# A change to a kernel

A Trainium2 kernel in raw Bass. Each change is traced through the code before it is run; then its result is given, and at the end why.

## The inputs

From the reference program:

~~~python
D_MODEL = 1024
BATCH = 1
SEQ = 512
DEPTH = 2
EXPAND = 2
D_INNER = EXPAND * D_MODEL
HEAD_DIM = 64
ROPE_THETA = 500000.0
ROPE_DIM = HEAD_DIM // 4
BLOCK = 128
EPS = 1e-6
DA_WIDTH = D_INNER // 2
DA_VDIM = 2 * HEAD_DIM
DA_HEADS = DA_WIDTH // DA_VDIM
HG_WIDTH = D_INNER - DA_WIDTH
HG_EXPAND = 128
HG_HEADS = HG_WIDTH // HG_EXPAND
HG_CHUNK = 64
SW_HEADS = D_INNER // HEAD_DIM
SW_KV_HEADS = SW_HEADS // 8
SW_WINDOW = 128
N_EVEN = (DEPTH + 1) // 2
N_ODD = DEPTH // 2
EVEN_SIZES = (DA_WIDTH, DA_WIDTH, DA_WIDTH, DA_WIDTH,
              HG_WIDTH, HG_WIDTH, HG_WIDTH, HG_WIDTH, HG_WIDTH)
ODD_SIZES = (D_INNER, SW_KV_HEADS * HEAD_DIM, SW_KV_HEADS * HEAD_DIM, D_INNER)
EVEN_IN = sum(EVEN_SIZES)
ODD_IN = sum(ODD_SIZES)
kernel_name = "hybrid_diffattn_hgrn2_swa_encoder"
_drawn_inputs = setup_inputs
def setup_inputs(seed: int = 0) -> dict:
    key = jax.random.key(seed)
    ks = jax.random.split(key, 16)
    f32 = jnp.float32
    nrm = lambda k, shp, sc: jax.random.normal(k, shp, f32) * sc
    return {
        "x": nrm(ks[0], (BATCH, SEQ, D_MODEL), 1.0),
        "norm_even": 1.0 + nrm(ks[1], (N_EVEN, D_MODEL), 0.02),
        "w_in_even": nrm(ks[2], (N_EVEN, D_MODEL, EVEN_IN), D_MODEL ** -0.5),
        "lambda_qk": nrm(ks[3], (N_EVEN, 4, HEAD_DIM), 0.1),
        "subln_w": 1.0 + nrm(ks[4], (N_EVEN, DA_VDIM), 0.02),
        "hgrn_norm_w": 1.0 + nrm(ks[5], (N_EVEN, HG_EXPAND), 0.02),
        "hgrn_lb_logits": nrm(ks[6], (2, N_EVEN, HG_WIDTH), 0.5),
        "w_out_even": nrm(ks[7], (N_EVEN, D_INNER, D_MODEL), D_INNER ** -0.5),
        "norm_odd": 1.0 + nrm(ks[8], (N_ODD, D_MODEL), 0.02),
        "w_in_odd": nrm(ks[9], (N_ODD, D_MODEL, ODD_IN), D_MODEL ** -0.5),
        "sink_logits": nrm(ks[10], (N_ODD, SW_HEADS), 0.5),
        "w_out_odd": nrm(ks[11], (N_ODD, D_INNER, D_MODEL), D_INNER ** -0.5),
        "final_norm": 1.0 + nrm(ks[12], (D_MODEL,), 0.02),
    }
def setup_inputs(seed=0):
    import zlib
    import numpy as np
    out = dict(_drawn_inputs(seed))
    spreads = {}
    factors = {'norm_even': 3.165,
     'lambda_qk': 8.0,
     'subln_w': 8.0,
     'hgrn_norm_w': 6.455,
     'norm_odd': 8.0,
     'sink_logits': 8.0,
     'final_norm': 2.893}
    for name, (base, spread) in spreads.items():
        noise = np.random.default_rng([zlib.crc32(name.encode()), seed]).standard_normal(out[name].shape)
        drawn = base * np.exp(spread * noise) if base else spread * noise
        out[name] = __import__('jax').numpy.asarray(drawn.astype(out[name].dtype))
    for name, factor in factors.items():
        out[name] = (out[name] * factor).astype(out[name].dtype)
    return out
~~~

## The kernel

This version passes the check below. Parts that the changes do not touch are left out, as marked.

~~~python
from contextlib import ExitStack
import numpy as np
import concourse.bass as bass
from concourse import mybir
ALU = mybir.AluOpType
ACT = mybir.ActivationFunctionType
AX_X = mybir.AxisListType.X
F32 = mybir.dt.float32
F32R = mybir.dt.float32r
BF16 = mybir.dt.bfloat16
U8 = mybir.dt.uint8
P = 128
SEQ = 512
DM = 1024
# ... lines 15 to 30 left out
EXP_LOG = "natural_log_exp_and_others"
# ... lines 32 to 34 left out
    def __init__(self, sem, per=0, lead=0, unit=1):
        self.sem, self.per, self.lead, self.unit = sem, per, lead, unit
    def at(self, h, n):
        return self.unit * (self.lead + self.per * h + n)
# ... lines 39 to 55 left out
        sem = lambda s: Count(ctx.enter_context(nc.semaphore(f"{name}_{s}")))
        self.squared, self.added, self.summed = map(sem, ("squared", "added", "summed"))
# ... lines 58 to 80 left out
class Unscaled:
    def __init__(self, nc, ctx, name, xT, w, hH, hL):
        sem = lambda s: Count(ctx.enter_context(nc.semaphore(f"{name}_{s}")))
        self.high, self.low = map(sem, ("high", "low"))
        self.xT, self.w, self.hH, self.hL = xT, w, hH, hL
    def split_high(self, act, k, of=None):
        of = self.xT[:, k] if of is None else of
        act.activation(self.hH[:, k], of, ACT.Copy, scale=self.w[:, k:k + 1]).then_inc(self.high.sem, 1)
    def split_low(self, dve, k, of=None):
        of = self.xT[:, k] if of is None else of
        dve.wait_ge(self.high.sem, self.high.at(0, k + 1))
        dve.scalar_tensor_tensor(out=self.hL[:, k], in0=of, scalar=self.w[:, k:k + 1],
                                 in1=self.hH[:, k].bitcast(F32), op0=ALU.mult,
                                 op1=ALU.subtract).then_inc(self.low.sem, 1)
class Handover:
    def __init__(self, nc, ctx, xT, wn, ones, eps, rstd):
# ... lines 97 to 106 left out
        self.third_high, self.third_low = (Count(ctx.enter_context(nc.semaphore(f"third_weights_{part}")))
                                           for part in ("high", "low"))
    def project(self, pe, w_hi, w_lo, bank, tiles):
        for k in tiles:
            pe.wait_ge(self.raw.low.sem, self.raw.low.at(0, k + 1))
# ... lines 112 to 114 left out
def even_layer(nc, w_raw, w_hi, w_lo, wn, rstd, xT, eye, ones, rope, eps, x, w_in, w_out, norm, lam, subln, hgw,
               rope_d, levels_d, eye_d, w_in_next, norm_next, over):
    with ExitStack() as ctx:
        sb = lambda name, shape, dt=F32: ctx.enter_context(nc.sbuf_tensor(name, shape, dt))
        sem = lambda name, *a, **k: Count(ctx.enter_context(nc.semaphore(name)), *a, **k)
# ... lines 120 to 161 left out
        S = [Bank(nc, ctx, "score0", 10, 0), Bank(nc, ctx, "score1", 10, 0)]
# ... lines 163 to 183 left out
        summed = sem("decays_summed", 2 * NC)
# ... lines 185 to 206 left out
        SECTION = {1: 5, 2: 6, 3: 7, 4: 4, 5: 8, 6: 3, 7: 0, 8: 1, 9: 2}
# ... lines 208 to 244 left out
        def _(sp):
            def load_x(a, i):
                part = x[2 * a * P:2 * (a + 1) * P, 2 * i * P:2 * (i + 1) * P].rearrange("(t p) d -> p t d", p=P)
                sp.dma_start(x_tiles[a][:, :, 2 * i * P:2 * (i + 1) * P], part).then_inc(x_landed[i].sem, DMA)
            def load_half(first, count):
                part, col = slice(first, first + 4), SECTION[7] * DM
                sp.dma_start(w_raw[0][:, part], w_cols[:, part, col:col + P]).then_inc(count.sem, DMA)
# ... lines 252 to 278 left out
            def move_q(h):
# ... lines 280 to 283 left out
                for c in range(2):
                    for part in range(2):
                        sp.dma_start(qs[HD * part:HD * part + HD, c, :].bitcast(F32),
                                     parts[HD * c:HD * c + HD, part, :].bitcast(F32)).then_inc(q_moved.sem, DMA)
# ... lines 288 to 313 left out
            def iteration(h, first, last):
# ... lines 315 to 317 left out
                if not last:
# ... lines 319 to 323 left out
                if not last:
# ... lines 325 to 341 left out
        def _(pe):
            pe.sem_inc(O.full.sem, 1)
            pe.sem_inc(W.full.sem, 1)
            def turn_x(k):
# ... lines 346 to 349 left out
                if k == 6:
                    pe.wait_ge(raw.low.sem, raw.low.at(0, 1))
# ... lines 352 to 363 left out
            def proj(h, n, first=0, end=KT):
                bank, use = bank_of(n)
                if n == -2 and first == 0:
                    pe.wait_ge(half_low.sem, half_low.at(0, 1))
                elif first == 0 or n == -2 and first <= 4 < end:
                    pe.wait_ge(w_low.sem, w_low.at(h, n))
                if first == 0:
                    if bank.free.due(h, use - 1):
                        pe.wait_ge(bank.free.sem, bank.free.at(h, use - 1))
                s = (n + 2) % 3
                for k in range(first, end):
                    if n == -2:
                        pe.wait_ge(raw.low.sem, raw.low.at(0, k + 1))
                    mm = split_product(pe, bank[:], w_hi[s][:, k], w_lo[s][:, k], hH[:, k], hL[:, k],
                                       k == 0, k == KT - 1)
                if end == KT:
                    mm.then_inc(bank.full.sem, 1)
# ... lines 381 to 519 left out
            def iteration(h, first, last):
# ... lines 521 to 546 left out
                if last:
# ... lines 548 to 618 left out
        def _(act):
            for i in range(2):
                part = x[2 * P:4 * P, 2 * i * P:2 * (i + 1) * P].rearrange("(t p) d -> p t d", p=P)
                act.dma_start(x_tiles[1][:, :, 2 * i * P:2 * (i + 1) * P], part).then_inc(x_landed[i].sem, DMA)
                if i == 0:
                    act.dma_start(eye[:], eye_d).then_inc(eye_landed.sem, DMA)
            act.preload_act_table_set(EXP_LOG)
            def keep_first_x():
                act.wait_ge(x_turned.sem, x_turned.at(0, 1))
                act.wait_ge(raw.low.sem, raw.low.at(0, 1))
                act.activation(xT[:, 0], XB[0][:], ACT.Copy).then_inc(x_kept[0].sem, 1)
            def keep_last_x(k):
                act.wait_ge(raw.low.sem, raw.low.at(0, KT))
# ... lines 632 to 635 left out
            def high(h, n):
                s = (n + 2) % 3
                act.wait_ge(w_in_sem[s].sem, w_in_sem[s].at(h, (n + 2) // 3))
                bank, use = bank_of(n - 3)
                if bank.full.due(h, use):
                    act.wait_ge(bank.full.sem, bank.full.at(h, use))
                act.activation(w_hi[s][:], w_raw[s][:], ACT.Copy).then_inc(w_high.sem, 1)
            def high_out(h, m):
# ... lines 644 to 646 left out
                elif O.full.due(h, 5):
# ... lines 648 to 711 left out
            def silu(h, n, into):
                bank, use = bank_of(n)
                act.wait_ge(bank.free.sem, bank.free.at(h, use))
                act.activation(into[:], into[:], ACT.Silu).then_inc(opened.sem, 1)
# ... lines 716 to 768 left out
            high(0, -1)
# ... lines 770 to 774 left out
            high(0, 0)
            rms.root(act, T)
            high(0, 1)
            act.wait_ge(lam_steps.sem, lam_steps.at(0, 2))
            act.activation(lam_e, lam_e, ACT.Exp).then_inc(lam_steps.sem, 1)
            high(0, 2)
# ... lines 781 to 784 left out
            def iteration(h, first, last, second=False):
                high(h, 3)
                soften(h, 0)
                high(h, 4)
# ... lines 789 to 798 left out
                high(h, 5)
# ... lines 800 to 805 left out
                high(h, 6)
# ... lines 807 to 809 left out
                high(h, 7)
# ... lines 811 to 817 left out
                if not first:
                    weigh_second(h, 3)
                    high(h, 8)
                silu(h, 4, query)
                silu(h, 5, gate_h)
# ... lines 823 to 827 left out
                if last:
# ... lines 829 to 831 left out
                silu(h, 6, gate_a)
                act.preload_act_table_set(EXP_LOG)
                if not first and not last:
                    keep_mix(h, 3)
                    keep_turned(h, 0)
                if not first and not last:
                    high_out(h, 0)
                if last:
                    end_of_last(h)
                    return
                if not first:
                    high(h, 9)
# ... lines 844 to 849 left out
                if first:
                    high(h, 8)
                root(h, 7, 2)
                if first:
                    high_out(h, 0)
                    high(h, 9)
# ... lines 856 to 859 left out
                high(h, 10)
                near_decays(h, 4)
                high(h, 11)
# ... lines 863 to 897 left out
        def _(dve):
# ... lines 899 to 948 left out
            def maxima(h, t):
                for c in range(2):
                    i = 2 * t + c
                    if t == 0 and S[c].free.due(h, -2):
                        dve.wait_ge(S[c].free.sem, S[c].free.at(h, -2))
                    dve.wait_ge(S[c].full.sem, S[c].full.at(h, t + 1))
                    dve.tensor_reduce(neg_max[:, i:i + 1], S[c][:], AX_X, ALU.max,
                                      negate=True).then_inc(neg_peak.sem, 1)
# ... lines 957 to 959 left out
            def weigh(h, t):
                b = weight[:, 2 * t + 1:2 * t + 2]
                dve.wait_ge(S[0].free.sem, S[0].free.at(h, t + 1))
                dve.wait_ge(S[1].free.sem, S[1].free.at(h, t + 1))
                if mixing.due(h, 4 * t):
                    dve.wait_ge(mixing.sem, mixing.at(h, 4 * t))
                dve.reciprocal(weight[:, 2 * t:2 * t + 2], row_sum[:, 2 * t:2 * t + 2]).then_inc(mixing.sem, 1)
                dve.wait_ge(mixing.sem, mixing.at(h, 4 * t + 1))
                dve.tensor_tensor(b, b, lam_t, ALU.mult).then_inc(mixing.sem, 1)
# ... lines 969 to 989 left out
            def gate_and_split(h, m):
# ... lines 991 to 999 left out
                elif final(h) and m == 0:
                    dve.wait_ge(PB[2].full.sem, PB[2].full.at(h, 2))
                elif O.full.due(h, -1 if m else 5):
# ... lines 1003 to 1006 left out
            def rotate(h, n):
                bank, use = bank_of(n)
                i = 0 if n == 7 else 5
                dve.wait_ge(bank.full.sem, bank.full.at(h, use))
                if roped.due(h, i):
                    dve.wait_ge(roped.sem, roped.at(h, i))
                dve.tensor_tensor(turned[:, 0], bank[:], rope[:, 0], ALU.mult).then_inc(roped.sem, 1)
                dve.stream_shuffle(turned[:, 1], bank[:], SWAP).then_inc(bank.free.sem, 1)
                dve.wait_ge(bank.free.sem, bank.free.at(h, use))
                dve.tensor_tensor(turned[:, 1], turned[:, 1], rope[:, 1], ALU.mult).then_inc(roped.sem, 1)
                dve.wait_ge(roped.sem, roped.at(h, i + 2))
                dve.tensor_tensor(turned[:, 0], turned[:, 0], turned[:, 1], ALU.add).then_inc(roped.sem, 1)
                dve.wait_ge(roped.sem, roped.at(h, i + 3))
                moved, count = (k_moved, 0) if n == 7 else (q_moved, 4)
                if moved.due(h, count):
                    dve.wait_ge(moved.sem, moved.at(h, count))
                if n == 7:
                    dve.tensor_scalar(parts[:, 0], turned[:, 0], SCALE, None, ALU.mult).then_inc(roped.sem, 1)
                    dve.wait_ge(roped.sem, roped.at(h, i + 4))
                    dve.scalar_tensor_tensor(out=parts[:, 1], in0=turned[:, 0], scalar=SCALE,
                                             in1=parts[:, 0].bitcast(F32), op0=ALU.mult,
                                             op1=ALU.subtract).then_inc(roped.sem, 1)
                else:
                    dve.tensor_copy(parts[:, 0], turned[:, 0]).then_inc(roped.sem, 1)
                    dve.wait_ge(roped.sem, roped.at(h, i + 4))
                    dve.tensor_tensor(parts[:, 1], turned[:, 0], parts[:, 0].bitcast(F32),
                                      ALU.subtract).then_inc(roped.sem, 1)
# ... lines 1034 to 1100 left out
            def low(h, n):
                s = (n + 2) % 3
                dve.wait_ge(w_high.sem, w_high.at(h, n))
                dve.tensor_tensor(w_lo[s][:], w_raw[s][:], w_hi[s][:].bitcast(F32),
                                  ALU.subtract).then_inc(w_low.sem, 1)
# ... lines 1106 to 1136 left out
            low(0, -1)
# ... lines 1138 to 1141 left out
            low(0, 0)
            first_lambda()
            scale_rope()
            rotate(-1, 7)
            low(0, 1)
            rotate(-1, 8)
            scale_vt(0, 0, 0)
            low(0, 2)
            last_lambda()
            scale(0, 1, keys[:, 0])
            def iteration(h, first, last, second=False):
                low(h, 3)
                gates(h, 0)
                scale(h, 2, keys[:, 1])
                low(h, 4)
                if second:
                    square_lows(h, 1)
                if first or second:
                    maxima(h, 0)
                gates(h, 1)
                if not first and not second:
                    maxima(h, 0)
                    square_lows(h, 1)
                weigh(h, 0)
                scale_vt(h, 3, 1 if first else 0)
                mixes(h, 0)
                if not first:
                    low(h, 5)
                maxima(h, 1)
                if first:
                    low(h, 5)
# ... lines 1173 to 1175 left out
                weigh(h, 1)
                both_keys(h)
                mixes(h, 1)
                low(h, 6)
                shift_keys(h)
                maxima(h, 2)
                far_differences(h)
                weigh(h, 2)
                maxima(h, 3)
                mixes(h, 2)
                if not first:
                    add_out(h, range(0, 2))
                    weigh(h, 3)
                scale(h, 4, query[:])
                scale(h, 5, gate_h[:])
                if first:
                    weigh(h, 3)
                if first:
                    low(h, 7)
# ... lines 1195 to 1197 left out
                if not first:
                    low(h, 7)
                    low(h, 8)
# ... lines 1201 to 1205 left out
                if last:
# ... lines 1207 to 1217 left out
                if not first:
                    low(h, 9)
# ... lines 1220 to 1226 left out
                if first:
                    low(h, 8)
                    low_out(h, 0)
                    low(h, 9)
# ... lines 1231 to 1237 left out
                if first:
# ... lines 1239 to 1241 left out
                    low(h, 10)
                    rotate(h, 7)
                    place_level(h, 3)
                    near_scale(h, 5)
                    low(h, 11)
# ... lines 1247 to 1249 left out
                    rotate(h, 8)
                else:
                    rotate(h, 7)
                    low(h, 10)
# ... lines 1254 to 1258 left out
                    low(h, 11)
                    rotate(h, 8)
# ... lines 1261 to 1314 left out
def odd_layer(nc, w_raw, w_hi, w_lo, rstd, xT, eye, rope, eps, w_in, w_out, norm_out, sink_d, band_d, out, over):
    with ExitStack() as ctx:
        sb = lambda name, shape, dt=F32: ctx.enter_context(nc.sbuf_tensor(name, shape, dt))
        sem = lambda name, *a, **k: Count(ctx.enter_context(nc.semaphore(name)), *a, **k)
# ... lines 1319 to 1331 left out
        summed = sb("summed", [P, SEQ])
# ... lines 1333 to 1349 left out
        S = [Bank(nc, ctx, f"odd_score{a}", 8) for a in range(2)]
# ... lines 1351 to 1367 left out
        swap, added = sem("halves_swapped", 8), sem("halves_added", 4)
        opened = sem("gate_opened", 2)
        spread_out = sem("weights_spread", 2)
        scaled_y, y_high, y_low = sem("odd_y_scaled", 2), sem("odd_y_high", 2), sem("odd_y_low", 2)
# ... lines 1372 to 1409 left out
        def turn_of(half, steady):
            return 3 * half + 1 if steady else 6
        block = ctx.enter_context(nc.Block())
        @block.sync
        def _(sp):
# ... lines 1415 to 1458 left out
            def iteration(h, zeroth, last):
                for n in (4,) if zeroth else (3, 4):
                    if last:
# ... lines 1462 to 1468 left out
                if not last:
# ... lines 1470 to 1492 left out
        def _(pe):
            def proj(h, n, first=0, end=KT):
                bank, use = bank_of(h, n)
                if first == 0:
                    if n == -3:
                        pe.wait_ge(over.third_low.sem, over.third_low.at(0, 1))
                    else:
                        pe.wait_ge(w_low.sem, w_low.at(h, n))
                    if bank.free.due(h, use - 1):
                        pe.wait_ge(bank.free.sem, bank.free.at(h, use - 1))
                s = slot(n)
                for k in range(first, end):
                    mm = split_product(pe, bank[:], w_hi[s][:, k], w_lo[s][:, k], hH[:, k], hL[:, k],
                                       k == 0, k == KT - 1)
                if end == KT:
                    mm.then_inc(bank.full.sem, through(h, n))
            def scores(h, half, t):
# ... lines 1510 to 1512 left out
                for a in range(2):
# ... lines 1514 to 1516 left out
                    for part in range(2):
                        keys = ks[:, bass.ds((2 * key_head(h, half) + part) * SEQ + lo * P, n * P)]
                        mm = pe.matmul(at, query, keys, start=part == 0, stop=part == 1)
# ... lines 1520 to 1530 left out
            def values(h, half, t, group):
# ... lines 1532 to 1537 left out
                for j in range(n):
                    value = v[:, lo + j, 2 * half + group].rearrange("p i f -> p (i f)")
                    for part in range(2):
                        mm = pe.matmul(at, value, probsT[:, part, j].rearrange("p a q -> p (a q)"),
                                       start=j == 0 and part == 0, stop=j == n - 1 and part == 1)
                if t % 2 == 1:
                    mm.then_inc(O.full.sem, 1)
            def turn_weight(h_before, before, use):
                if W.free.due(h_before + before, use - 1):
                    pe.wait_ge(W.free.sem, W.free.at(h_before + before, use - 1))
                pe.wait_ge(spread_out.sem, spread_out.at(h_before, before + 1))
                for t in range(NC):
                    mm = pe.transpose(W[:, t * P:(t + 1) * P], spread[:, 2 * t:2 * t + 2].rearrange("p a f -> p (a f)"),
                                      eye[:])
                mm.then_inc(W.full.sem, 1)
            def out_tile(h, j):
                bank, use = tile_bank(j)
                pe.wait_ge(y_low.sem, y_low.at(h, 0))
                pe.wait_ge(o_low.sem, o_low.at(h, 0))
                pe.wait_ge(bank.free.sem, bank.free.at(h, use - 1))
                for m in range(2):
                    mm = split_product(pe, bank[:], o_hi[:, m, j * P:(j + 1) * P], o_lo[:, m, j * P:(j + 1) * P],
                                       y[:, m, 0], y[:, m, 1], m == 0, m == 1)
                mm.then_inc(bank.full.sem, 1)
            def turn_values(g):
                pe.wait_ge(PB[1].free.sem, PB[1].free.at(0, g - 2))
                if v_kept.due(0, g):
                    pe.wait_ge(v_kept.sem, v_kept.at(0, g))
                for c in range(NC):
                    mm = pe.transpose(T[0][:, c * P:(c + 1) * P], vt[:, c * P:(c + 1) * P], eye[:])
                mm.then_inc(v_turned.sem, 1)
            def first_head():
                proj(0, -3)
                turn_values(0)
                proj(0, -2)
                proj(0, -1)
                turn_values(1)
                proj(0, 0, 0, 3)
                pe.wait_ge(k_moved.sem, k_moved.at(0, 4))
                scores(0, 0, 0)
                proj(0, 0, 3)
                pe.wait_ge(v_kept.sem, v_kept.at(0, 2))
                turns(0, 0, 0)
                scores(0, 0, 1)
                proj(0, 1, 0, 4)
                values(0, 0, 0, 0)
                turns(0, 0, 1)
                scores(0, 0, 2)
                proj(0, 1, 4)
# ... lines 1587 to 1595 stand in the diff
                proj(0, 2, 7)
                proj(0, 3, 0, 2)
                values(0, 0, 3, 0)
                turns(0, 1, 0)
                scores(0, 1, 1)
                turn_weight(0, 0, turn_of(1, False))
                proj(0, 3, 2)
                values(0, 1, 0, 0)
                turns(0, 1, 1)
                scores(0, 1, 2)
                proj(0, 4, 0, 4)
                values(0, 1, 1, 0)
                turns(0, 1, 2)
                scores(0, 1, 3)
                proj(0, 4, 4)
                values(0, 1, 2, 0)
            def half_step(h, half, group, group_before, last):
                n = 1 if half == 0 else 3
                before, h_before = 1 - half, (h if half else h - 1)
                turns(h_before, before, 3)
                scores(h, half, 0)
                proj(h, n, 0, 4)
                values(h_before, before, 3, group if half else group_before)
                proj(h, n, 4, 8)
                turns(h, half, 0)
                scores(h, half, 1)
                turn_weight(h_before, before, turn_of(half, True))
                proj(h, n + 1, 0, 4)
                values(h, half, 0, group)
                proj(h, n + 1, 4, 8)
                turns(h, half, 1)
                scores(h, half, 2)
                out_tile(h, 4 * half)
                values(h, half, 1, group)
                out_tile(h, 4 * half + 1)
                turns(h, half, 2)
                scores(h, half, 3)
                out_tile(h, 4 * half + 2)
                values(h, half, 2, group)
                out_tile(h, 4 * half + 3)
            def iteration(h, group, group_before, last=False):
                half_step(h, 0, group, group_before, last)
                if not last:
                    half_step(h, 1, group, group_before, last)
            def late_tile(j, bank, use):
                h = HEADS - 1
# ... lines 1642 to 1671 left out
            def last_values(t):
# ... lines 1673 to 1678 left out
                for j in range(n):
                    value = v[:, lo + j, 3].rearrange("p i f -> p (i f)")
                    for part in range(2):
                        mm = pe.matmul(at, value, probsT[:, part, j].rearrange("p a q -> p (a q)"),
                                       start=j == 0 and part == 0, stop=j == n - 1 and part == 1)
# ... lines 1684 to 1706 left out
            iteration(HEADS - 1, 1, 1, last=True)
# ... lines 1708 to 1754 left out
        def _(act):
            def high(h, n):
                s = slot(n)
                act.wait_ge(w_in_sem[s].sem, w_in_sem[s].at(h, (n + 2) // SLOTS))
                if n != 1:
                    bank, use = bank_of(h, n - (SLOTS if n > 1 else 3))
                    act.wait_ge(bank.full.sem, bank.full.at(h, use))
                act.activation(w_hi[s][:], w_raw[s][:], ACT.Copy).then_inc(w_high.sem, 1)
# ... lines 1763 to 1773 left out
                                   accum_out=row_sum[:, i:i + 1]).then_inc(softened[a].sem, 1)
            def high_turn(h, half, t):
                _, n = window(t)
                for a in range(2):
                    act.wait_ge(T[a].full.sem, T[a].full.at(h, tile_use(half, t)))
                    act.activation(probsT[:, 0, 0:n, a], chunked(T[a][:, 0:n * P]),
                                   ACT.Copy).then_inc(probs_high[a].sem, 1)
            def spread_weight(h, half):
                act.wait_ge(weighed.sem, weighed.at(h, 2 * half + 2))
                act.activation(spread[:], weight[:, 8 * half:8 * half + 8].unsqueeze(2).broadcast_to([P, 2 * NC, HD]),
                               ACT.Copy).then_inc(spread_out.sem, 1)
            def swap_halves(h, half, i):
                act.wait_ge(O.full.sem, O.full.at(h, 2 * half + i + 1))
                by_head = O[:].rearrange("p (t a q) -> p t a q", t=2, a=2)
                act.activation(swapped[0:HD, 0:2], by_head[HD:P, :, 0], ACT.Copy).then_inc(swap.sem, 1)
                act.activation(swapped[HD:P, 0:2], by_head[0:HD, :, 1], ACT.Copy).then_inc(swap.sem, 1)
            def high_y(h, half):
                act.wait_ge(scaled_y.sem, scaled_y.at(h, half + 1))
                act.wait_ge(W.full.sem, W.full.at(h, 6))
                act.activation(y[:, half, 0], gated[:, half], ACT.Copy).then_inc(y_high.sem, 1)
            def exp_sink(h, half):
                act.wait_ge(sink_shift.sem, sink_shift.at(h, half + 1))
                at = weight[:, 8 * half:8 * half + 8]
                act.activation(at, at, ACT.Exp).then_inc(sink_exp.sem, 1)
            def silu(h, n, half):
                bank, use = bank_of(h, n)
                act.wait_ge(bank.free.sem, bank.free.at(h, use))
                act.activation(gate[:, half], gate[:, half], ACT.Silu).then_inc(opened.sem, 1)
            def keep_values(g):
                act.wait_ge(v_turned.sem, v_turned.at(0, g + 1))
                act.activation(v[:, :, 2 * g:2 * g + 2, 0], T[0][:].rearrange("p (c e f) -> p c e f", e=2, f=HD),
                               ACT.Copy).then_inc(v_high.sem, 1)
            high(0, -2)
            high(0, -1)
            high(0, 0)
            keep_values(0)
            high(0, 1)
            keep_values(1)
            def half_step(h, half, zeroth, last):
                before, h_before = 1 - half, (h if half else h - 1)
                first, outs = zeroth and not half, not zeroth and not half
                if not first:
                    high_turn(h_before, before, 3)
                if outs:
                    high_y(h - 1, 0)
                    high_out(h - 1, 0)
# ... lines 1820 to 1839 stand in the diff
                else:
                    high(h, 6)
                if outs:
# ... lines 1843 to 1848 stand in the diff
                exp_sink(h, half)
            def iteration(h, zeroth, last):
                half_step(h, 0, zeroth, last)
                if not last:
                    half_step(h, 1, zeroth, last)
            def high_first_y():
                act.wait_ge(scaled_y.sem, scaled_y.at(HEADS - 1, 1))
                act.wait_ge(q_moved.sem, q_moved.at(HEADS - 1, 4))
                act.activation(parts[:, 0], gated[:, 0], ACT.Copy).then_inc(y_high.sem, 1)
            def swap_last():
                act.wait_ge(PB[1].full.sem, PB[1].full.at(HEADS - 1, 2))
                act.wait_ge(O.free.sem, O.free.at(HEADS - 1, 3))
                by_head = PB[1][:].rearrange("p (t a q) -> p t a q", t=2, a=2)
                act.activation(swapped[0:HD, 0:2], by_head[HD:P, :, 0], ACT.Copy).then_inc(swap.sem, 1)
                act.activation(swapped[HD:P, 0:2], by_head[0:HD, :, 1], ACT.Copy).then_inc(swap.sem, 1)
            def exp_pair_sink(p):
                act.wait_ge(pair_shift.sem, pair_shift.at(0, p + 1))
                at = weight[:, 8 + 4 * p:12 + 4 * p]
                act.activation(at, at, ACT.Exp).then_inc(pair_exp.sem, 1)
            def spread_pair(p):
                act.wait_ge(pair_weighed.sem, pair_weighed.at(0, 2 * p + 2))
                act.wait_ge(W.full.sem, W.full.at(HEADS - 1, 5))
                of = weight[:, 8 + 4 * p:12 + 4 * p].unsqueeze(2).broadcast_to([P, NC, HD])
                act.activation(spread[:, 4 * p:4 * p + 4], of, ACT.Copy).then_inc(pair_spread.sem, 1)
            def high_pair(p):
                act.wait_ge(W.free.sem, W.free.at(HEADS - 1, 7 + p))
                act.wait_ge(W.full.sem, W.full.at(HEADS - 1, 6))
                act.activation(y[:, 1, 0, pair(p)], gated[:, 1, pair(p)], ACT.Copy).then_inc(pair_high.sem, 1)
            def square_rows(p, ats):
                for n, (t, i) in ats:
                    act.wait_ge(row_turned[p].sem, row_turned[p].at(0, n))
                    act.activation(ks[:, (2 * t + i) * SEQ:(2 * t + i + 1) * SEQ], ROWS[t, i][0][:], ACT.Square,
                                   accum_out=row_squares[:, t, i:i + 1]).then_inc(row_squared[p].sem, 1)
            def root_rows(p):
                at = row_rstd[:, 2 * p:2 * p + 2]
                act.wait_ge(row_rooted[p].sem, row_rooted[p].at(0, 1))
                act.activation(at, at, ACT.Ln, bias=eps, scale=1.0 / DM).then_inc(row_rooted[p].sem, 1)
                act.wait_ge(row_rooted[p].sem, row_rooted[p].at(0, 2))
                act.activation(at, at, ACT.Exp, scale=-0.5).then_inc(row_rooted[p].sem, 1)
            def scale_weighted(t, i, n):
                at = rows[t][:, i * SEQ:(i + 1) * SEQ]
                act.wait_ge(row_rooted[t // 2].sem, row_rooted[t // 2].at(0, 3))
                act.wait_ge(row_weighted.sem, row_weighted.at(0, n))
                act.activation(at, at, ACT.Copy, scale=row_rstd[:, t:t + 1]).then_inc(kept_scalar.sem, 1)
            iteration(0, True, False)
            with act.Fori(1, HEADS - 1) as h:
                iteration(h, False, False)
            iteration(HEADS - 1, False, True)
            silu(HEADS - 1, 2, 1)
            act.preload_act_table_set(EXP_LOG)
# ... lines 1899 to 1929 left out
        def _(dve):
# ... lines 1931 to 1940 left out
            def scale_gate(h, n, half, weight_use=None):
                bank, use = bank_of(h, n)
                dve.wait_ge(bank.full.sem, bank.full.at(h, use))
                if weight_use is not None:
                    dve.wait_ge(W.free.sem, W.free.at(h, weight_use))
                dve.tensor_tensor(gate[:, half], bank[:], rstd[:], ALU.mult).then_inc(bank.free.sem, through(h, n))
            ROTATED = {-5: -15, -3: -10, -1: -5, 0: 0, 1: 0, 3: 5}
            def rotate(h, n):
                bank, use = bank_of(h, n)
                i = ROTATED[n]
                dve.wait_ge(bank.full.sem, bank.full.at(h, use))
                if roped.due(h, i):
                    dve.wait_ge(roped.sem, roped.at(h, i))
                dve.tensor_tensor(turned[:, 0], bank[:], rope[:, 0], ALU.mult).then_inc(roped.sem, 1)
                dve.stream_shuffle(turned[:, 1], bank[:], SWAP).then_inc(bank.free.sem, through(h, n))
                dve.wait_ge(bank.free.sem, bank.free.at(h, use))
                dve.tensor_tensor(turned[:, 1], turned[:, 1], rope[:, 1], ALU.mult).then_inc(roped.sem, 1)
                dve.wait_ge(roped.sem, roped.at(h, i + 2))
                dve.tensor_tensor(turned[:, 0], turned[:, 0], turned[:, 1], ALU.add).then_inc(roped.sem, 1)
            def part(h, n):
                i = ROTATED[n]
                dve.wait_ge(roped.sem, roped.at(h, i + 3))
                if n in (-3, 0):
                    dve.wait_ge(k_moved.sem, k_moved.at(0, 4 if n else 8))
                elif n == -1:
                    dve.wait_ge(q_moved.sem, q_moved.at(0, 0))
                elif n > 0:
                    dve.wait_ge(q_moved.sem, q_moved.at(h, 4 * (n // 2)))
                dve.tensor_copy(parts[:, 0], turned[:, 0]).then_inc(roped.sem, 1)
                dve.wait_ge(roped.sem, roped.at(h, i + 4))
                dve.tensor_tensor(parts[:, 1], turned[:, 0], parts[:, 0].bitcast(F32),
                                  ALU.subtract).then_inc(roped.sem, 1)
# ... lines 1973 to 1976 left out
            def maxima(h, half, t):
                lo, n = window(t)
                i, at = 8 * half + 2 * t, (lo - t + 1) * P
                if t == 0:
                    take_sinks(h, half)
                    dve.wait_ge(lowered.sem, lowered.at(h, half + 1))
                for a in range(2):
                    dve.wait_ge(S[a].full.sem, S[a].full.at(h, tile_use(half, t)))
                    if T[a].full.due(h, tile_use(half, t) - 2):
                        dve.wait_ge(T[a].full.sem, T[a].full.at(h, tile_use(half, t) - 2))
                    dve.sem_inc(mask_go.sem, 1)
                    dve.tensor_tensor_reduce(out=probs[:, t % 2, a, 0:n * P], in0=S[a][:, 0:n * P],
                                             in1=band[:, at:at + n * P], scale=-SCALE, scalar=lowest[:, half, a:a + 1],
                                             op0=ALU.add, op1=ALU.min,
                                             accum_out=neg_max[:, i + a:i + a + 1]).then_inc(S[a].free.sem, 1)
            def low_turn(h, half, t):
                _, n = window(t)
                for a in range(2):
                    dve.wait_ge(probs_high[a].sem, probs_high[a].at(h, tile_use(half, t)))
                    dve.tensor_tensor(probsT[:, 1, 0:n, a], chunked(T[a][:, 0:n * P]),
                                      probsT[:, 0, 0:n, a].bitcast(F32), ALU.subtract).then_inc(T[a].free.sem, 1)
# ... lines 1998 to 2001 left out
            def shift_sink(h, half):
                for a in range(2):
                    dve.wait_ge(S[a].free.sem, S[a].free.at(h, tile_use(half, NC - 1)))
                sinks = sink[:, bass.ds(2 * KT * half + 2 * h, 2)].unsqueeze(1).broadcast_to([P, NC, 2])
                by_tile = lambda ap: ap[:, 8 * half:8 * half + 8].rearrange("p (t a) -> p t a", a=2)
                dve.tensor_tensor(by_tile(weight), by_tile(neg_max), sinks, ALU.add).then_inc(sink_shift.sem, 1)
            def weigh(h, half):
                at = slice(8 * half, 8 * half + 8)
                dve.wait_ge(sink_exp.sem, sink_exp.at(h, half + 1))
                for a in range(2):
                    dve.wait_ge(softened[a].sem, softened[a].at(h, tile_use(half, NC - 1)))
                dve.tensor_tensor(weight[:, at], weight[:, at], row_sum[:, at], ALU.add).then_inc(weighed.sem, 1)
                dve.wait_ge(weighed.sem, weighed.at(h, 2 * half + 1))
                dve.reciprocal(weight[:, at], weight[:, at]).then_inc(weighed.sem, 1)
            def add_halves(h, half, i):
                dve.wait_ge(swap.sem, swap.at(h, 4 * half + 2 * i + 2))
                by_head = O[:].rearrange("p (t a q) -> p t a q", t=2, a=2)
                to = chunked(summed[:])[:, 2 * i:2 * i + 2]
                dve.tensor_tensor(to[0:HD], by_head[0:HD, :, 0], swapped[0:HD, 0:2],
                                  ALU.add).then_inc(added.sem, 1)
                dve.tensor_tensor(to[HD:P], by_head[HD:P, :, 1], swapped[HD:P, 0:2],
                                  ALU.add).then_inc(O.free.sem, 1)
            def apply_weight(h, before, use):
                dve.wait_ge(W.full.sem, W.full.at(h, use))
                dve.tensor_tensor(gated[:, before], W[:], gate[:, before], ALU.mult).then_inc(W.free.sem, 1)
            def scale_y(h_before, before, h, use):
                dve.wait_ge(W.free.sem, W.free.at(h, use))
                dve.wait_ge(added.sem, added.at(h_before, 2 * before + 2))
                dve.wait_ge(O.free.sem, O.free.at(h_before, 2 * before + 2))
                dve.tensor_tensor(gated[:, before], gated[:, before], summed[:], ALU.mult).then_inc(scaled_y.sem, 1)
# ... lines 2032 to 2035 left out
            def add_out(h, j):
                bank, use = tile_bank(j)
                dve.wait_ge(bank.full.sem, bank.full.at(h, use))
                dve.wait_ge(bank.free.sem, bank.free.at(h, use - 1))
                dve.tensor_tensor(xT[:, j], xT[:, j], bank[:], ALU.add).then_inc(bank.free.sem, 1)
            def low(h, n):
                s = slot(n)
                dve.wait_ge(w_high.sem, w_high.at(h, n))
                dve.tensor_tensor(w_lo[s][:], w_raw[s][:], w_hi[s][:].bitcast(F32),
                                  ALU.subtract).then_inc(w_low.sem, 1)
            def low_out(h, m):
                dve.wait_ge(o_high.sem, o_high.at(h, m + 1))
                dve.tensor_tensor(o_lo[:, m], o_raw[:, m], o_hi[:, m].bitcast(F32),
                                  ALU.subtract).then_inc(o_low.sem, 1)
            dve.wait_ge(over.rms.rooted.sem, over.rms.rooted.at(0, 1))
            take_values(0)
            scale_rope()
            low(0, -2)
            rotate(0, -5)
            part(0, -5)
            low(0, -1)
            dve.wait_ge(landed.sem, landed.at(0, 2))
            dve.tensor_scalar(neg_sink[:], sink[:], -1.0, None, ALU.mult).then_inc(ready.sem, 1)
            dve.wait_ge(ready.sem, ready.at(0, 1))
            rotate(0, -3)
            keep_values(0)
            part(0, -3)
            take_values(1)
            low(0, 0)
            low(0, 1)
            def half_step(h, half, zeroth, last):
                before, h_before = 1 - half, (h if half else h - 1)
                first, use = zeroth and not half, turn_of(half, not zeroth)
                out = lambda j: zeroth or add_out(h, 4 * half + j)
                if not first:
                    low_turn(h_before, before, 3)
                maxima(h, half, 0)
                if first:
                    keep_values(1)
                    rotate(0, -1)
                if not first:
                    weigh(h_before, before)
                if half:
                    low(h, 4)
                elif not first:
# ... lines 2081 to 2088 stand in the diff
                    low(h, 5)
                low_turn(h, half, 0)
                maxima(h, half, 1)
                if first:
                    part(0, -1)
                    rotate(0, 0)
                else:
                    apply_weight(h, before, use)
                    scale_y(h_before, before, h, use)
                if not zeroth:
                    rotate(h, 2 * half + 1)
                    part(h, 2 * half + 1)
                if not half and not first:
                    low_y(h - 1, 1)
                low_turn(h, half, 1)
                maxima(h, half, 2)
# ... lines 2105 to 2114 stand in the diff
                if last:
                    low(h, 3)
                if not zeroth:
                    scale_gate(h, 2 * half + 2, 1 - half, use)
                add_halves(h, half, 0)
                out(1)
                if not zeroth:
                    low_turn(h, half, 2)
                    maxima(h, half, 3)
                out(2)
                shift_sink(h, half)
                if last:
                    low(h, 4)
                elif not half:
                    low(h, 3)
                else:
# ... lines 2131 to 2142 stand in the diff
                dve.tensor_tensor(xT[:, j], xT[:, j], bank[:], ALU.add).then_inc(bank.free.sem, 1)
            def low_first_y():
                dve.wait_ge(y_high.sem, y_high.at(HEADS - 1, 1))
                dve.tensor_tensor(parts[:, 1], gated[:, 0], parts[:, 0].bitcast(F32),
                                  ALU.subtract).then_inc(y_low.sem, 1)
            def add_last_halves():
                dve.wait_ge(swap.sem, swap.at(HEADS - 1, 8))
                by_head = PB[1][:].rearrange("p (t a q) -> p t a q", t=2, a=2)
                to = chunked(summed[:])[:, 2:4]
                dve.tensor_tensor(to[0:HD], by_head[0:HD, :, 0], swapped[0:HD, 0:2],
                                  ALU.add).then_inc(added.sem, 1)
                dve.tensor_tensor(to[HD:P], by_head[HD:P, :, 1], swapped[HD:P, 0:2],
                                  ALU.add).then_inc(PB[1].free.sem, 1)
            def shift_pair_sink(p):
                for a in range(2):
                    dve.wait_ge(S[a].free.sem, S[a].free.at(HEADS - 1, tile_use(1, 2 * p + 1)))
                sinks = sink[:, 2 * KT + 2 * (HEADS - 1):2 * KT + 2 * HEADS].unsqueeze(1).broadcast_to([P, 2, 2])
                by_tile = lambda ap: ap[:, 8 + 4 * p:12 + 4 * p].rearrange("p (t a) -> p t a", a=2)
                dve.tensor_tensor(by_tile(weight), by_tile(neg_max), sinks, ALU.add).then_inc(pair_shift.sem, 1)
            def weigh_pair(p):
                at = slice(8 + 4 * p, 12 + 4 * p)
                dve.wait_ge(pair_exp.sem, pair_exp.at(0, p + 1))
                for a in range(2):
                    dve.wait_ge(softened[a].sem, softened[a].at(HEADS - 1, tile_use(1, 2 * p + 1)))
                dve.tensor_tensor(weight[:, at], weight[:, at], row_sum[:, at], ALU.add).then_inc(pair_weighed.sem, 1)
                dve.wait_ge(pair_weighed.sem, pair_weighed.at(0, 2 * p + 1))
                dve.reciprocal(weight[:, at], weight[:, at]).then_inc(pair_weighed.sem, 1)
            def gate_pair(p):
                dve.wait_ge(PB[1].free.sem, PB[1].free.at(HEADS - 1, 1))
                dve.wait_ge(added.sem, added.at(HEADS - 1, 2 + p + 1))
                if p:
                    dve.wait_ge(PB[1].free.sem, PB[1].free.at(HEADS - 1, 2))
                else:
                    dve.wait_ge(O.free.sem, O.free.at(HEADS - 1, 3))
                dve.tensor_tensor(gated[:, 1, pair(p)], gate[:, 1, pair(p)], summed[:, pair(p)],
                                  ALU.mult).then_inc(pair_gated.sem, 1)
            def weight_pair(p):
                dve.wait_ge(W.full.sem, W.full.at(HEADS - 1, 7 + p))
                dve.wait_ge(pair_gated.sem, pair_gated.at(0, p + 1))
                dve.tensor_tensor(gated[:, 1, pair(p)], gated[:, 1, pair(p)], W[:, pair(p)],
                                  ALU.mult).then_inc(W.free.sem, 1)
            def low_pair(p):
                dve.wait_ge(pair_high.sem, pair_high.at(0, p + 1))
                dve.tensor_tensor(y[:, 1, 1, pair(p)], gated[:, 1, pair(p)], y[:, 1, 0, pair(p)].bitcast(F32),
                                  ALU.subtract).then_inc(pair_low.sem, 1)
            def add_two(p, j):
# ... lines 2189 to 2216 left out
            maxima(HEADS - 1, 1, 0)
            weigh(HEADS - 1, 0)
            low_turn(HEADS - 1, 0, 3)
            add_late(4, W, 4)
            add_late(5, PB[0], 4)
            add_halves(HEADS - 1, 0, 1)
            low_turn(HEADS - 1, 1, 0)
            maxima(HEADS - 1, 1, 1)
            shift_pair_sink(0)
            apply_weight(HEADS - 1, 0, 5)
            scale_y(HEADS - 1, 0, HEADS - 1, 5)
            low_first_y()
            low_turn(HEADS - 1, 1, 1)
            maxima(HEADS - 1, 1, 2)
# ... lines 2231 to 2233 left out
            maxima(HEADS - 1, 1, 3)
            shift_pair_sink(1)
            low_turn(HEADS - 1, 1, 2)
            add_halves(HEADS - 1, 1, 0)
            gate_pair(0)
            low_turn(HEADS - 1, 1, 3)
# ... lines 2240 to 2268 left out
def hybrid_encoder(nc, x, norm_even, w_in_even, lambda_qk, subln_w, hgrn_norm_w, w_out_even, norm_odd, w_in_odd,
                   sink_logits, w_out_odd, final_norm, rope_d, levels_d, eye_d, band_d, out):
    with ExitStack() as ctx:
# ... lines 2272 to 2277 left out
        w_hi, w_lo = ([sb(f"w_{part}{i}", [P, KT, P], F32R) for i in range(3)] for part in ("hi", "lo"))
# ... lines 2279 to 2326 left out
~~~

## The check

Each version is built for the chip and then run in the instruction-level simulator with its race detector on. The run must end, and the outputs must be finite and agree with the reference within bounds. A version can fail by a data race, a semaphore race, a deadlock, NaN or inf, wrong values, a read of memory that it has not written, or a refusal by the build. The simulator fills memory that was never written with NaN and refuses most reads of bytes that still belong to an earlier tile. The race detector takes semaphore waits and drains, with what follows from them, as order. Queue order serves between TensorE's matmuls and transposes, except in the row-tile case below; on another engine it does not order a compute instruction's write after an earlier compute instruction's read, whatever the distance. It also counts as data races, when nothing orders them, two engines on one PSUM bank and 32-partition quadrant, reads included; two matmuls from different row tiles of one tiling mode into one bank and quadrant; and two Pool instructions in which different Q7 cores both read or both write the same 16 partitions, the cores being counted from each operand's start partition. A wait on an engine's compute instruction covers its earlier compute instructions. Most reads of SBUF or PSUM bytes last written under another tensor's name are refused, padding included.

## Change 1, to the kernel above

~~~diff
--- before.py
+++ after.py
@@ -1587,9 +1587,9 @@
                 values(0, 0, 1, 0)
                 turns(0, 0, 2)
                 scores(0, 0, 3)
-                proj(0, 2, 0, 5)
+                proj(0, 2, 0, 6)
                 values(0, 0, 2, 0)
-                proj(0, 2, 5, 7)
+                proj(0, 2, 6, 7)
                 turns(0, 0, 3)
                 pe.wait_ge(k_moved.sem, k_moved.at(0, 8))
                 scores(0, 1, 0)
@@ -1820,20 +1820,27 @@
                     high_out(h - 1, 1)
                 if half:
                     high(h, 4)
+                if half and not zeroth:
                     high(h, 5)
                 soft_max(h, half, 0)
+                if half and zeroth:
+                    high(h, 5)
                 if not first:
                     spread_weight(h_before, before)
                     swap_halves(h_before, before, 1)
-                    if zeroth:
-                        silu(0, 1, 0)
+                if not zeroth:
                     silu(h_before, 4 - 2 * half, half)
                 high_turn(h, half, 0)
                 if first:
                     high(0, 2)
-                act.preload_act_table_set(EXP_LOG)
+                if not zeroth:
+                    act.preload_act_table_set(EXP_LOG)
                 soft_max(h, half, 1)
-                if not half:
+                if half and zeroth:
+                    silu(0, 1, 0)
+                    silu(0, 2, 1)
+                    act.preload_act_table_set(EXP_LOG)
+                elif not half:
                     high(h, 3)
                     if last:
                         high(h, 4)
@@ -1843,6 +1850,8 @@
                     high_y(h - 1, 1)
                 high_turn(h, half, 1)
                 soft_max(h, half, 2)
+                if half and zeroth:
+                    high(h, 6)
                 swap_halves(h, half, 0)
                 high_turn(h, half, 2)
                 soft_max(h, half, 3)
@@ -2081,8 +2090,6 @@
                     low_out(h - 1, 0)
                     low_out(h - 1, 1)
                     low_y(h - 1, 0)
-                if zeroth and half:
-                    scale_gate(0, 2, 1)
                 if not first:
                     add_halves(h_before, before, 1)
                 if half:
@@ -2105,10 +2112,6 @@
                 if first:
                     low(0, 2)
                     part(0, 0)
-                elif zeroth:
-                    rotate(0, 3)
-                    part(0, 3)
-                if zeroth:
                     low_turn(h, half, 2)
                     maxima(h, half, 3)
                 out(0)
@@ -2131,12 +2134,35 @@
                     low(h, 6)
                 if first:
                     scale_gate(0, 1, 0)
-                elif zeroth:
-                    scale_gate(h, 4, 0, use)
                 out(3)
+            def second_step():
+                use = turn_of(1, False)
+                low_turn(0, 0, 3)
+                maxima(0, 1, 0)
+                weigh(0, 0)
+                low(0, 4)
+                scale_gate(0, 2, 1)
+                add_halves(0, 0, 1)
+                low_turn(0, 1, 0)
+                maxima(0, 1, 1)
+                low(0, 5)
+                rotate(0, 3)
+                part(0, 3)
+                low_turn(0, 1, 1)
+                maxima(0, 1, 2)
+                apply_weight(0, 0, use)
+                scale_y(0, 0, 0, use)
+                add_halves(0, 1, 0)
+                low_turn(0, 1, 2)
+                maxima(0, 1, 3)
+                shift_sink(0, 1)
+                low(0, 6)
+                scale_gate(0, 4, 0, use)
             def iteration(h, zeroth, last):
                 half_step(h, 0, zeroth, last)
-                if not last:
+                if zeroth:
+                    second_step()
+                elif not last:
                     half_step(h, 1, zeroth, last)
             def add_late(j, bank, use):
                 dve.wait_ge(bank.full.sem, bank.full.at(HEADS - 1, use))
~~~

### Trace

1. The hunks, in order.
 - PE `first_head`: `proj(0, 2, ...)` is split at k=6 instead of 5, around `values(0, 0, 2, 0)`.
 - ACT `half_step`: in the zeroth iteration's second half, `high(0, 5)` moves behind `soft_max(0, 1, 0)`. `silu(0, 1, 0)` and `silu(0, 2, 1)` (buffer `gate`) move behind `soft_max(0, 1, 1)`, followed by the preload. The zeroth first half loses its preload.
 - ACT: `high(0, 6)` moves behind `soft_max(0, 1, 2)`.
 - DVE `half_step`: the branches for zeroth with half=1 go (`scale_gate(0, 2, 1)`, `rotate(0, 3)`, `part(0, 3)`, `scale_gate(h, 4, 0, use)`). The first half keeps `low_turn`/`maxima` for its late tiles.
 - DVE `second_step`: a new straight list for (h=0, half=1). It touches `gate`, `gated`, `summed`, `turned`, `parts`, `w_lo`, banks S, T, O, W and PB, and semaphores `W.free`, `added`, `O.free`, `roped`, `w_low`.

2. PE split. `for k in range(first, end)` runs 0..5, 6, then 7. `start` is k == 0 and stop is k == 7, so each k still runs once. Waits sit at `first == 0`, and the increment at `end == KT`. No wait moves, and `values` writes O, not the projection bank. Nothing arises here.

3. DVE order for (0, 1), old against new.
 - Old: low_turn(0,0,3), maxima(1,0), weigh, low 4, scale_gate 2, add_halves(0,0,1), low 5, low_turn(1,0), maxima(1,1), apply_weight, scale_y, low_turn(1,1), maxima(1,2), rotate 3, part 3, low_turn(1,2), maxima(1,3), add_halves(0,1,0), shift_sink, low 6, scale_gate 4.
 - New: up to add_halves(0,0,1) the same; then low_turn(1,0), maxima(1,1), low 5, rotate 3, part 3, low_turn(1,1), maxima(1,2), apply_weight, scale_y, add_halves(0,1,0), low_turn(1,2), maxima(1,3), shift_sink, low 6, scale_gate 4.
 - No call is lost, so the total counts agree.

4. Can the new orders deadlock?
 - DVE `low(0, 5)` waits for `w_high`. ACT gives it after `soft_max(0, 1, 0)`, which needs `maxima(0, 1, 0)`, already issued.
 - `rotate(0, 3)` waits for projection 3. PE reaches its end behind `turn_weight(0, 0, 6)`, which needs `spread_out`. ACT's `spread_weight` needs only `weigh(0, 0)`.
 - `apply_weight` waits for `W.full` use 6, set by that same turn_weight.
 - `high(0, 6)` is issued after `soft_max(0, 1, 2)`, which needs maxima(1,2). DVE's `low(0, 6)` comes much later.
 - `add_halves(0, 1, 0)` waits for `swap` count 4+0+2 = 6. ACT's swap_halves needs `O.full` at 3, set by values(0,1,1). PE reaches that after scores(0,1,2) and the first part of projection 4, whose bank, apparently the one projection 2 used, is freed by scale_gate 2. The bank map is left out.
 - PE does not need maxima(1,3) or low_turn(1,2) for this. No cycle appears on the printed lines.

5. Is `gate[:, 0]` read before its Silu? `apply_weight` has no wait on `opened`. ACT runs silu(0,1,0) and silu(0,2,1) behind soft_max(1,1), ahead of `high_turn(0, 1, 1)`. DVE's `low_turn(0, 1, 1)` waits `probs_high[a]` for that turn, and it precedes apply_weight in the new list. That wait covers the earlier ACT instructions, so the moved apply_weight reads the opened gate. This closes, and it explains why apply_weight was placed late.

6. `scale_gate(0, 4, 0, use)` overwrites `gate[:, 0]` after apply_weight read it. `dve.wait_ge(W.free.sem, W.free.at(h, weight_use))` with use 6 waits for apply_weight's own increment. The kernel thus guards a DVE write after a DVE read with an explicit wait. Closed.

7. `rotate(0, 3)` and `part(0, 3)` moved up. `turned` is guarded by `roped` at 5, reached by part(0,0). `parts` is guarded by `q_moved.at(0, 4)`. Steady iterations already place rotate(h, 3) between maxima(1,1) and maxima(1,2), so this matches their position. The SP lines that move q are left out, so nothing is claimed for them.

8. `summed`. scale_y reads all of it: `dve.tensor_tensor(gated[:, before], gated[:, before], summed[:], ALU.mult).then_inc(scaled_y.sem, 1)`. add_halves(0,1,0) takes `to = chunked(summed[:])[:, 2 * i:2 * i + 2]`, with i=0 columns 0..255, and writes `to[0:HD]`, then `to[HD:P]`. In the new list the two are neighbours. What orders that write after the read?
 - add_halves' only wait is `swap` at 6. No `scaled_y` wait stands between.
 - The swap increments come from ACT, whose earlier DVE-dependent work is soft_max(0,1,2), i.e. maxima(0,1,2). That was issued before apply_weight and scale_y.
 - ACT's `high(0, 6)` in between waits for projection 2 and the weight load, not for scale_y.
 - ACT's `O.full` at 3 comes from PE. PE's prior needs, among them low_turn(1,1), softened tiles, spread_out and PB freeing, are produced ahead of scale_y.
 - scale_y's own wait on `W.free` reaches apply_weight, not scale_y itself.
 So no path from scale_y's completion to this write exists.

9. Did the old order have one? Yes. After scale_y it ran maxima(1,2), which ACT's soft_max(1,2) awaits before swap_halves(0,1,0), so the swap wait covered scale_y. `rotate`'s waits on `roped` at i+2 and i+3, counted on DVE instructions after scale_y, also covered it. Both covers were moved in front of scale_y.

10. Does the queue itself serve? The check states that outside TensorE, queue order does not order a compute instruction's write after an earlier compute instruction's read, whatever the distance. The Trainium skill's VectorE page describes a DRAIN between operations, but it calls that a start-to-start gap and not a visibility fence. It cannot stand in for the missing wait.

11. Remaining places.
 - `swapped`: ACT rewrites it in swap_halves(0,1,0) behind soft_max(1,2), whose maxima follows add_halves(0,0,1). Ordered.
 - `gated[:, 0]`: scale_y waits for apply_weight through `W.free`.
 - The dropped preload in the zeroth first half follows no Silu in that half, and `high(0, 6)` is still issued once. Neither alters values.

12. Weighing. The only fault found is the unordered write of `summed[0:64, 0:256]` (then partitions 64..127) by add_halves(0,1,0) against the read in scale_y(0,0,0,6). It arises on every schedule, since no semaphore links them, and it lies in straight-line code of the zeroth iteration. No deadlock or refusal precedes it on the printed lines. The forecast is a data race reported on `summed`.

Verdict before the run: it fails with a data race (chance of passing: 6 in 100).

### Result

The version failed with a data race.

~~~text
RaceCondition: Single-core race (core 0)
WRITE(summed) without proper synchronization with prior op READ(summed) which is DVE instruction #1197, but this WRITE is only synchronized with DVE instructions through #1196.
Prior Instruction I-7384 : DVE TensorTensor wait:S[odd_out_free]>=2 out=[dt.float32@gated_set:[[1024, 128], [1, 512]]] in=[dt.float32@gated_set:[[1024, 128], [1, 512]], dt.float32@summed_set:[[512, 128], [1, 512]]] op=AluOpType.mult  update:S[odd_y_scaled]++1
Current Instruction I-7386 : DVE TensorTensor wait:S[halves_swapped]>=6 out=[dt.float32@summed_set:[[512, 64], [1, 256]]] in=[dt.float32@bank_odd_out_set:[[512, 64], [256, 2], [1, 128]], dt.float32@vt2_set:[[512, 64], [1, 256]]] op=AluOpType.add  update:S[halves_added]++1
~~~

## Trying a fix

Step 8 found this fault. I-7384 is `scale_y(0, 0, 0, use)`, DVE instruction #1197, which reads `summed`. I-7386 is the first write of `add_halves(0, 1, 0)`. Its wait, `halves_swapped` at 6, reaches only #1196, so a wait for `odd_y_scaled` at 1 is missing.

~~~diff
--- before.py
+++ after.py
@@ -2153,4 +2153,5 @@
                 apply_weight(0, 0, use)
                 scale_y(0, 0, 0, use)
+                dve.wait_ge(scaled_y.sem, scaled_y.at(0, 1))
                 add_halves(0, 1, 0)
                 low_turn(0, 1, 2)
~~~

The first increment of `odd_y_scaled` comes from this `scale_y`, so a wait for 1 orders both writes of `add_halves` after the read. It cannot deadlock, because its producer is already issued on the same engine. Steady steps are covered by the `roped` waits of `rotate`, and the last step by `low_first_y`. The remaining risk is a hidden second race, likely around left-out transfers or bank waits in the new order. Chance of passing: 84 in 100.

The patched version passed the check.

The run confirms that the added wait orders the two writes of `add_halves(0, 1, 0)` after the read, and that no second fault or deadlock lay behind it in the simulator; the patched version was not run on a chip. The patch cures the fault and keeps every move of the change. A wait directly before the writes of this call of `add_halves` would also do. One sentence before the run is inexact: the message gives #1196 as the reach of the write as a whole, not of its wait for `halves_swapped`. On the printed lines that wait leads back to `maxima(0, 1, 2)`, taking `soft_max` to wait for it, and `apply_weight` is reached by the wait on `W.free` in `scale_y`.

## Why change 1 failed

The deciding rule is the check's: off TensorE, queue order does not order a compute instruction's write after an earlier compute instruction's read, whatever the distance. Before the change, `rotate(0, 3)` and `part(0, 3)` stood between the two, and their waits on `roped` at 7, 8 and 9 are met by DVE instructions issued after `scale_y`, so they covered its read.

Harm on a chip is not shown here, since no version was run on one. The Trainium skill's VectorE page measures stale same-engine reads after writes; this fault is the other direction, a write after a read.

The trace in hindsight. Step 8 decided it, with step 9 naming the lost cover.

One detail is false: step 9 gives `rotate` a wait on `roped` at i+3, but in the odd layer `rotate` has the one at i+2 and the one at i+3 is in `part`; the cover it names is real. Rested on left-out lines, among others: step 8's high(0, 6) "waits for projection 2", since `SLOTS` is not printed; PE's needs of low_turn(1,1) and softened tiles in step 8; the bank map in step 4; and, in steps 4, 8, 9 and 11, what `soft_max` waits for, since its body is left out. The `roped` cover in step 9 is printed and suffices alone.

The pass of the patched version, with one added wait, settles for the simulator the doubts about deadlock in step 4, `gate` in steps 5 and 6, `turned` and `parts` in step 7, and `swapped` in step 11. The trace named no second fault, and the run showed none.

To carry over. When instructions are moved out from between a read and a later write of the same buffer on one engine other than TensorE, check whether their semaphore waits were the only order between the two, and trace what the writer's remaining wait actually covers.
